# A change to a kernel

A Trainium2 kernel in raw Bass. Each change is traced through the code before it is run; then its result is given, and at the end why.

## The inputs

From the reference program:

~~~python
D_MODEL = 1024
BATCH = 1
SEQ = 256
DEPTH = 1
DEC_BATCH = 1
DEC_SEQ = 1024
PAST_LEN = 128
A_HEADS = 8
A_HEAD_DIM = 64
A_WIDTH = A_HEADS * A_HEAD_DIM
A_CONV = 5
A_CHUNK = 64
B_GROUPS = ((128, 1), (512, 4), (2048, 16))
B_HEADS_PER_GROUP = 4
B_HEADS = B_HEADS_PER_GROUP * len(B_GROUPS)
B_HEAD_DIM = 64
B_WIDTH = B_HEADS * B_HEAD_DIM
B_OUT_WIDTH = B_HEADS_PER_GROUP * B_HEAD_DIM
B_BLOCK = 64
N_EXPERTS = 16
D_EXPERT = 1024
CAPACITY_FACTOR = 2
EPS = 1e-6
NEG = -1e30
SPLIT_POINTS = (3 * A_WIDTH,
                4 * A_WIDTH,
                4 * A_WIDTH + 2 * A_HEADS,
                4 * A_WIDTH + 4 * A_HEADS,
                4 * A_WIDTH + 4 * A_HEADS + 3 * B_WIDTH)
IN_WIDTH = 4 * A_WIDTH + 4 * A_HEADS + 3 * B_WIDTH + 2 * D_MODEL
kernel_name = "hybrid_deltanet_dilated_attn_ec_moe_encoder"
_drawn_inputs = setup_inputs
def setup_inputs(seed: int = 0) -> dict:
    key = jax.random.key(seed)
    ks = jax.random.split(key, 20)
    f32 = jnp.float32
    nrm = lambda k, shape, scale: jax.random.normal(k, shape, f32) * scale
    dt0 = jnp.exp(jax.random.uniform(ks[6], (DEPTH, 2, A_HEADS), f32, math.log(1e-3), math.log(1e-1)))
    return {
        "x_prompt": nrm(ks[0], (BATCH, SEQ, D_MODEL), 1.0),
        "x_sample": nrm(ks[1], (DEC_BATCH, DEC_SEQ, D_MODEL), 1.0),
        "norm_mix": 1.0 + nrm(ks[2], (DEPTH, D_MODEL), 0.02),
        "w_in": nrm(ks[3], (DEPTH, D_MODEL, IN_WIDTH), D_MODEL ** -0.5),
        "conv_w": nrm(ks[4], (DEPTH, A_CONV, 3 * A_WIDTH), A_CONV ** -0.5),
        "a_log": jnp.log(jax.random.uniform(ks[5], (DEPTH, 2, A_HEADS), f32, 1.0, 16.0)),
        "dt_bias": dt0 + jnp.log(-jnp.expm1(-dt0)),
        "a_norm": 1.0 + nrm(ks[7], (DEPTH, A_HEAD_DIM), 0.02),
        "w_proj_a": nrm(ks[8], (DEPTH, A_WIDTH, D_MODEL), A_WIDTH ** -0.5),
        "w_proj_b": nrm(ks[9], (DEPTH, B_OUT_WIDTH, D_MODEL), B_OUT_WIDTH ** -0.5),
        "w_out": nrm(ks[10], (DEPTH, D_MODEL, D_MODEL), D_MODEL ** -0.5),
        "norm_ffn": 1.0 + nrm(ks[11], (DEPTH, D_MODEL), 0.02),
        "w_router": nrm(ks[12], (DEPTH, D_MODEL, N_EXPERTS), D_MODEL ** -0.5),
        "w_gate": nrm(ks[13], (DEPTH, N_EXPERTS, D_MODEL, D_EXPERT), D_MODEL ** -0.5),
        "w_up": nrm(ks[14], (DEPTH, N_EXPERTS, D_MODEL, D_EXPERT), D_MODEL ** -0.5),
        "w_down": nrm(ks[15], (DEPTH, N_EXPERTS, D_EXPERT, D_MODEL), D_EXPERT ** -0.5),
        "norm_final": 1.0 + nrm(ks[16], (D_MODEL,), 0.02),
    }
def setup_inputs(seed=0):
    import zlib
    import numpy as np
    out = dict(_drawn_inputs(seed))
    spreads = {}
    factors = {'norm_mix': 2.969, 'a_norm': 4.656, 'norm_ffn': 3.375, 'norm_final': 2.861}
    for name, (base, spread) in spreads.items():
        noise = np.random.default_rng([zlib.crc32(name.encode()), seed]).standard_normal(out[name].shape)
        drawn = base * np.exp(spread * noise) if base else spread * noise
        out[name] = __import__('jax').numpy.asarray(drawn.astype(out[name].dtype))
    for name, factor in factors.items():
        out[name] = (out[name] * factor).astype(out[name].dtype)
    return out
~~~

## The kernel

This version passes the check below. Parts that the changes do not touch are left out, as marked.

~~~python
from contextlib import ExitStack, contextmanager
from dataclasses import dataclass
import numpy as np
import concourse.bass as bass
from concourse import mybir
ALU = mybir.AluOpType
ACT = mybir.ActivationFunctionType
F32 = mybir.dt.float32
U32 = mybir.dt.uint32
AX = mybir.AxisListType
P = 128
D = 1024
KT = D // P
TS, TP = 1024, 256
T = TS + TP
NT = T // P
# ... lines 17 to 20 left out
A_TILES = 12
TOK_COLS = 3360
TOK_BLOCK = 336
TOK_BLOCKS = TOK_COLS // TOK_BLOCK
@contextmanager
def signals(nc):
    held = []
    def signal(name):
        held.append(nc.alloc_semaphore(name))
# ... lines 30 to 33 left out
HEADS, HD = 8, 64
CH = 64
STEPS = T // CH
# ... lines 37 to 55 left out
        sb = lambda n, s, d=F32: ctx.enter_context(nc.sbuf_tensor(n, s, d))
        ps = lambda n, s: ctx.enter_context(nc.psum_tensor(n, s, F32))
        sem = ctx.enter_context(signals(nc))
# ... lines 59 to 140 left out
GROUPS = (1, 4, 16)
def phase_channels(nc, io, dr, nT, nT_lo, ident):
    with ExitStack() as ctx:
        sb = lambda n, s, d=F32: ctx.enter_context(nc.sbuf_tensor(n, s, d))
        ps = lambda n, s: ctx.enter_context(nc.psum_tensor(n, s, F32))
        sem = ctx.enter_context(signals(nc))
# ... lines 147 to 150 left out
        power = sb("ch_power", [P, A_TILES])
        headsum = sb("ch_headsum", [P, P])
# ... lines 153 to 186 left out
        with nc.Block() as block:
            @block.sync
            def _(sp):
# ... lines 190 to 198 left out
                def store(c, b):
                    sp.wait_ge(kn_done, c + 1)
                    for h in range(2):
                        part = slice(HD * h, HD * h + HD)
                        for lo, hi, at in ((0, S_STEPS, 0), (S_STEPS, STEPS, GAP - T)):
                            dst = dr["qkv_ch"][lo:hi, :, bass.ds(2 * c + h, 1), :].rearrange("n d h t -> d (n h) t")
                            sp.dma_start(dst, kn[part, b, lo * CH + at:hi * CH + at].rearrange("p (n t) -> p n t", t=CH)).then_inc(kn_out[b], 16)
# ... lines 206 to 215 left out
            def _(pool):
# ... lines 217 to 220 left out
                def store(c, b, i):
                    pool.wait_ge(tok_done, 3 * c + 3)
                    pool.dma_start(dr["qkv_tok"][:, bass.ds(c * P, P)].rearrange("(t p) c -> p t c", p=P), tok[:, b]).then_inc(tok_out[b], 16)
# ... lines 224 to 282 left out
            def _(act):
# ... lines 284 to 325 left out
                def permute(c, b, dilation, j):
# ... lines 327 to 330 left out
                    length = (TS if j < 2 else TP) // dilation
# ... lines 332 to 351 left out
            def _(dve):
# ... lines 353 to 366 left out
                def convolve(c, b):
# ... lines 368 to 370 left out
                    for j in range(CONV):
# ... lines 372 to 374 left out
                        else:
                            dve.wait_ge(conv_step, CONV * c + j)
                            dve.scalar_tensor_tensor(out=conv[:], in0=raw[:, b, j:j + GAP], scalar=tap, in1=conv[:],
                                                     op0=ALU.mult, op1=ALU.add).then_inc(conv_step, 1)
# ... lines 379 to 390 left out
GH = 4
WIN = 2 * P
OUT_W = GH * HD + 2 * GH
V_ROWS = QK_COLS
UNIT_HEADS = [2 * (s % 2) + s // 2 for s in range(GH)]
LOADED_AHEAD = 3
UNITS = 3 * NT
ORDER = (*range(TS // P, NT), *range(TS // P))
V_RING = 5
V_BLOCKS = NT + 2
def v_blocks(n):
    low = n if ORDER[n] >= TS // P else n + 1
    return low, low + 1
def bias_of(t, g):
# ... lines 405 to 411 stand in the diff
        sem = ctx.enter_context(signals(nc))
# ... lines 413 to 419 stand in the diff
        negmax = sb("at_negmax", [P, 2, GH])
        stage = sb("at_stage", [P, LOADED_AHEAD, 3, OUT_W])
# ... lines 422 to 431 stand in the diff
        max_done = sem("at_max_done")
        neg_done = sem("at_neg_done")
        exp_done = sem("at_exp_done")
# ... lines 435 to 439 left out
        def places_of(t):
            tile = ORDER[t]
            prompt = tile >= TS // P
# ... lines 443 to 445 left out
            for g, f in enumerate(GROUPS):
                length = n // f
                rows = dr["att_out"][first:first + n, g * OUT_W:(g + 1) * OUT_W].rearrange("(t f) c -> f t c", f=f)
                if length >= P:
                    phase, at = (tile * P) // length, (tile * P) % length
                    out.append((rows[phase, at:at + P, :], (slice(0, P), g)))
                else:
                    for x in range(P // length):
                        out.append((rows[tile * (P // length) + x], (slice(x * length, (x + 1) * length), g)))
# ... lines 455 to 480 stand in the diff
                def store(t):
                    for rows, part in places_of(t):
                        sp.wait_ge(row_done, 3 * t + part[1] + 1)
                        sp.dma_start(rows, stage[part[0], t % LOADED_AHEAD, part[1], :]).then_inc(stored[t % LOADED_AHEAD], 16)
                for t in range(NT):
# ... lines 486 to 501 stand in the diff
                def score(u):
                    t, g = u // 3, u % 3
                    b = t % LOADED_AHEAD
                    pe.wait_ge(qk_loaded[b][g], 32 * (t // LOADED_AHEAD + 1))
                    if u >= 2:
                        pe.wait_ge(biased, u - 1)
                    for h in range(GH):
                        rows = slice(HD * (h % 2), HD * (h % 2) + HD)
# ... lines 510 to 520 left out
                def weigh(u):
# ... lines 522 to 525 left out
                    blocks = v_blocks(t)
# ... lines 527 to 544 left out
            def _(act):
                def rows_out(u):
                    t, g = u // 3, u % 3
                    act.wait_ge(weighed, u + 1)
                    act.copy(stage[:, t % LOADED_AHEAD, g, 0:GH * HD], values[:, u % 2, 0:GH * HD]).then_inc(row_done, 1)
# ... lines 550 to 554 left out
                def exponentials(u):
                    t, g = u // 3, u % 3
                    b = t % LOADED_AHEAD
# ... lines 558 to 560 left out
                    act.activation(negmax[:, u % 2, :], stage[:, b, g, GH * HD:GH * HD + GH], ACT.Copy, scale=-1.0).then_inc(neg_done, 1)
                    act.wait_ge(neg_done, u + 1)
                    if u >= 3:
                        act.wait_ge(turned_done, u - 2)
                    for slot, h in enumerate(UNIT_HEADS):
# ... lines 566 to 571 stand in the diff
                    if 0 <= u - 2 < UNITS:
                        turned_out(u - 2)
                    if u < UNITS:
                        exponentials(u)
            @block.vector
            def _(dve):
                def maxima(u):
# ... lines 579 to 590 stand in the diff
                    top = stage[:, b, g, GH * HD:GH * HD + GH]
                    dve.tensor_reduce(top.rearrange("p (j r) -> p r j", r=2), s[:, u % 2].rearrange("p (r j) c -> p r j c", r=2), AX.X, ALU.max).then_inc(max_done, 1)
                def turned_out(u):
                    dve.wait_ge(turned_done, u + 1)
# ... lines 595 to 597 left out
                for u in range(UNITS + 2):
                    if u < UNITS:
                        maxima(u)
# ... lines 601 to 623 stand in the diff
    return s, (S_STEPS + STEPS if prompt else S_STEPS) - 1 - s
def bc_head(a, n=HD):
    return a.unsqueeze(2).to_broadcast([P, NH, n])
BETA_AT, ALPHA_AT, V_AT, Z_AT, GATE_AT = 0, 16, 32, 800, 1312
COLS = 5 * HEADS
GROUP_COUNT = TOK_BLOCKS * NT
def step_at(s):
    return 21 + 15 * s // 4
def phase_tokens(nc, io, dr, nT, nT_lo, ident):
    with ExitStack() as ctx:
        sb = lambda n, s, d=F32: ctx.enter_context(nc.sbuf_tensor(n, s, d))
        ps = lambda n, s: ctx.enter_context(nc.psum_tensor(n, s, F32))
        sem = ctx.enter_context(signals(nc))
# ... lines 637 to 641 left out
        stage = sb("tk_stage", [P, 2, NT, TOK_BLOCK])
        bias = sb("dc_bias", [P, 2, HEADS])
        rate = sb("dc_rate", [P, 2, HEADS])
        tri = sb("dc_tri", [P, 3, P])
# ... lines 646 to 653 left out
        rows = sb("sc_rows", [P, 2, 2 * NH, CH])
        cols = sb("sc_cols", [P, 2, 5, NH])
# ... lines 656 to 658 left out
        causal = sb("sc_causal", [P, CH])
        own = sb("sc_own", [P, CH // BLK])
# ... lines 661 to 668 left out
        stored = [sem(f"tk_stored{b}") for b in range(2)]
        mm_done = sem("tk_mm_done")
        copied = {0: sem("tk_copied_act"), 1: sem("tk_copied_dve")}
# ... lines 672 to 680 left out
        qk_loaded = [sem(f"sc_qk_loaded{b}") for b in range(2)]
# ... lines 682 to 688 left out
        decay_done = sem("sc_decay_done")
        bdecay_done = sem("sc_bdecay_done")
        qt_done = sem("sc_qt_done")
# ... lines 692 to 697 stand in the diff
        halves = (slice(0, HD), slice(HD, P))
        def chunks_of(s):
            return places(s, s >= S_STEPS)
# ... lines 701 to 703 left out
        with nc.Block() as block:
            @block.sync
            def _(sp):
                def load_weights(c):
                    if c >= 1:
# ... lines 709 to 714 stand in the diff
                def store_decay():
                    sp.wait_ge(a_step, 9)
                    sp.dma_start(dr["cols"].rearrange("(t p) c -> p t c", p=P), dcols[:].rearrange("p t d k h -> p t (d k h)")).then_inc(dc_out, 16)
# ... lines 718 to 720 left out
                def load_step(s):
                    b = s % 2
                    if s == 0:
                        sp.wait_ge(dc_out, 48)
                    if s >= 2:
                        sp.wait_ge(prod_done, s - 1)
                        sp.wait_ge(qt_done, s - 1)
                        sp.wait_ge(growth_done, s - 1)
                        sp.wait_ge(bdecay_done, s - 1)
                    for d, chunk in enumerate(chunks_of(s)):
                        half = halves[d]
                        sp.dma_start(rows[half, b], dr["rows"][d, chunk:chunk + 1].rearrange("n r t -> (n r) t").partition_broadcast(HD)).then_inc(rows_loaded[b], 16)
                        sp.dma_start(cols[half, b].rearrange("p k h -> p (k h)"), dr["cols"][chunk * CH:chunk * CH + CH, COLS * d:COLS * d + COLS]).then_inc(rows_loaded[b], 16)
                        sp.dma_start(qk[half, b], dr["qkv_ch"][chunk, :, 0:2 * NH, :]).then_inc(qk_loaded[b], 16)
# ... lines 735 to 744 left out
                sp.dma_start(bias[:].rearrange("p d h -> p (d h)"), io["dt_bias"].partition_broadcast(P)).then_inc(dc_loaded, 16)
                sp.dma_start(rate[:].rearrange("p d h -> p (d h)"), io["a_log"].partition_broadcast(P)).then_inc(dc_loaded, 16)
                sp.dma_start(tri[:], io["tri"]).then_inc(dc_loaded, 16)
                sp.dma_start(causal[:], io["causal"]).then_inc(const_in, 16)
                sp.dma_start(own[:], io["own_block"]).then_inc(const_in, 16)
                for n in SLOTS_N:
# ... lines 751 to 757 stand in the diff
                    for s in due(n, -2):
# ... lines 759 to 766 stand in the diff
            def _(pool):
                pool.memset(zero, 0.0).then_inc(zeroed, 1)
                pool.wait_ge(zeroed, 1)
                for r in (0, PAD + TS, 2 * PAD + TS + TP):
                    pool.dma_start(dr["v_att"][:, r:r + PAD, :].rearrange("g p c -> p g c"), zero).then_inc(pads_built, 16)
                pool.wait_ge(stored[0], 32)
                pool.wait_ge(stored[1], 16)
                for g_, f in enumerate(GROUPS):
                    for base, at, length in ((PAD, 0, TS), (2 * PAD + TS, TS, TP)):
# ... lines 776 to 781 left out
            def _(pe):
                def multiply(n):
# ... lines 784 to 787 left out
                    if n >= BANKS:
                        pe.wait_ge(copied[t % 2], n // 2 - 1)
# ... lines 790 to 877 left out
            def _(dve):
# ... lines 879 to 954 left out
                def diagonal(s, done):
                    b = s % 2
                    blocks = laq[:, b, 0].rearrange("p h (k c) -> p h k c", c=BLK)
# ... lines 958 to 987 left out
INV_P = 80
AT_ONCE = 3
def transfers(count, r):
    return len(range(r, count, AT_ONCE))
PROBLEMS = NH
def inversion(nc, io, dr, sem, spare):
    pairs = [spare[0:INV_P, n:n + 2].rearrange("p s k c -> p s (k c)") for n in range(0, HELD, 2)]
# ... lines 995 to 1001 stand in the diff
    out = [sem(f"iv_out{r}") for r in range(AT_ONCE)]
# ... lines 1003 to 1021 stand in the diff
                m = BLK - 1 - n if d == 0 else n
                rows, known = (slice(0, m), slice(m, BLK)) if d == 0 else (slice(m + 1, BLK), slice(0, m + 1))
                shape = [INV_P, PROBLEMS, BLK - 1 - n, n + 1]
                t = term[:, d, 0:shape[1] * shape[2] * shape[3]].rearrange("p (q r c) -> p q r c", q=shape[1], r=shape[2])
                if n:
                    engine.wait_ge(rows_done, 2 * (n - 1) + d + 1)
                engine.tensor_tensor(t, over(u, d, slice(None), rows)[:, :, :, m].unsqueeze(3).to_broadcast(shape), over(x, d, known, slice(m, m + 1))[:, :, 0].unsqueeze(2).to_broadcast(shape),
                                     ALU.mult).then_inc(terms_done, 1)
                updates.append((over(x, d, known, rows), t))
            for d, (dst, t) in enumerate(updates):
                engine.wait_ge(terms_done, 2 * n + d + 1)
                engine.tensor_tensor(dst, dst, t, ALU.add).then_inc(rows_done, 1)
        engine.wait_ge(rows_done, 2 * (BLK - 1))
        for d in range(2):
            engine.tensor_copy(xt[:, d], x[:, d].rearrange("p r q c -> p c q r")).then_inc(turned, 1)
        engine.wait_ge(turned, 2)
        for form, src in ((0, xt), (1, x)):
            for n, (d, k, rows) in enumerate(parts):
                n += form * len(parts)
                if n >= AT_ONCE:
                    engine.wait_ge(out[n % AT_ONCE], 16 * (n // AT_ONCE))
# ... lines 1043 to 1049 stand in the diff
        body(c, c % RING, c // RING, False)
    with engine.Fori(1, S_STEPS // RING) as i:
        for b in range(RING):
            body(RING * i + b, b, i, False)
    for c in range(S_STEPS, STEPS):
        body(c, c % RING, c // RING, True)
LOADED_EARLY = 2
# ... lines 1057 to 1065 stand in the diff
        tok = chunk * CH
        engine.dma_start(kv[half].rearrange("p k h c -> p (k h c)"), dr["qkv_tok"][bass.ds(tok, CH), NH * HD:]).then_inc(loaded, 16)
        engine.dma_start(cols[half].rearrange("p k h -> p (k h)"), dr["cols"][bass.ds(tok, CH), COLS * d:COLS * d + COLS]).then_inc(loaded, 16)
@dataclass
class EarlyLoads:
    la: list
    blk: list
    kv: list
    cols: list
    masks: tuple
    const_in: object
    loaded: list
    def start(self, engine, io, dr):
# ... lines 1079 to 1085 stand in the diff
    masks = sb("dl_mask16", [P, CH]), sb("dl_mask32", [P, CH]), sb("dl_spread", [P, CH]), sb("dl_eye64", [P, HD])
    return EarlyLoads(**of, masks=masks, const_in=nc.alloc_semaphore("dl_const_in"), loaded=[nc.alloc_semaphore(f"dl_loaded{b}") for b in range(LOADED_EARLY)])
def phase_delta(nc, io, dr, begun, load_ahead):
    with ExitStack() as ctx:
        sb = lambda n, s, d=F32: ctx.enter_context(nc.sbuf_tensor(n, s, d))
        ps = lambda n, s: ctx.enter_context(nc.psum_tensor(n, s, F32))
        sem = ctx.enter_context(signals(nc))
        la = [*begun.la, *(sb(f"dl_la{r}", DELTA_SHAPES["la"]) for r in range(LOADED_EARLY, RING))]
        blk = [*begun.blk, *(sb(f"dl_blk{r}", DELTA_SHAPES["blk"]) for r in range(LOADED_EARLY, RING))]
        kv = [*begun.kv, *(sb(f"dl_kv{r}", DELTA_SHAPES["kv"]) for r in range(LOADED_EARLY, RING))]
        cols = [*begun.cols, *(sb(f"dl_cols{r}", DELTA_SHAPES["cols"]) for r in range(LOADED_EARLY, RING))]
# ... lines 1097 to 1108 left out
        mask16, mask32, spread, eye64 = begun.masks
# ... lines 1110 to 1115 left out
        loaded = [*begun.loaded, *(sem(f"dl_loaded{b}") for b in range(LOADED_EARLY, RING))]
        stored = [sem(f"dl_stored{b}") for b in range(2)]
# ... lines 1118 to 1126 left out
        with nc.Block() as block:
            @block.sync
            def _(sp):
                def load(s, b, i, prompt):
                    if early(s, LOADED_EARLY):
# ... lines 1132 to 1138 stand in the diff
                        sp.dma_start(dr["o_delta"][d, bass.ds(chunk * CH, CH), :], ostage[HD * d:HD * d + HD, b % 2].rearrange("p h c -> p (h c)")).then_inc(stored[b % 2], 16)
                def turn(s, b, i, prompt):
                    load(s, b, i, prompt)
                    if isinstance(s, int) and s == S_STEPS:
                        load_ahead(sp)
                    if not early(s, 3):
                        store(s - 3, b + 1, prompt and s - 3 >= S_STEPS)
# ... lines 1146 to 1148 left out
                for b in range(2):
                    sp.wait_ge(stored[b], 32 * STEPS // 2)
            @block.gpsimd
            def _(pool):
                pool.wait_ge(const_in, 64)
                def prepare(s, b, i, prompt):
                    pool.wait_ge(loaded[b], 16 * LOADS * (i + 1))
                    if not early(s, RING):
                        pool.wait_ge(os_done, s - RING + 1)
                    for form, dst, ready in ((0, x, x_ready), (1, xt, xt_ready)):
                        pool.tensor_tensor(dst[:, b].rearrange("p h (k c) -> p h k c", c=BLK), blk[b][:, form].unsqueeze(2).to_broadcast([P, NH, CH // BLK, BLK]),
                                           spread[:].rearrange("p (k c) -> p k c", c=BLK).unsqueeze(1).to_broadcast([P, NH, CH // BLK, BLK]), ALU.mult).then_inc(ready, 1)
                    pool.tensor_tensor(bg[:, b], cols[b][:, 0, :], cols[b][:, 1, :], ALU.mult).then_inc(bg_done, 1)
                    pool.tensor_tensor(rhs[:, b, :, 0, :], kv[b][:, 1], bc_head(cols[b][:, 0, :]), ALU.mult)
                    pool.wait_ge(bg_done, s + 1)
                    pool.tensor_tensor(rhs[:, b, :, 1, :], kv[b][:, 0], bc_head(bg[:, b]), ALU.mult).then_inc(rhs_ready, 1)
                    pool.tensor_tensor(la[b][:, KD], kv[b][:, 0], bc_head(cols[b][:, 2, :]), ALU.mult)
                    pool.tensor_tensor(ei[:, b], eye64[:].unsqueeze(1).to_broadcast([P, NH, HD]), bc_head(cols[b][:, 3, :]), ALU.mult).then_inc(prepared, 1)
# ... lines 1167 to 1286 left out
            def _(dve):
# ... lines 1288 to 1304 left out
                def carried(s, b):
# ... lines 1306 to 1309 left out
                    dve.tensor_tensor(paired(qeb[:]), paired(la[b][:, QT]), mq[:, :, :, 0, :], ALU.subtract).then_inc(mq_out, 1)
# ... lines 1311 to 1323 left out
def delta_constants():
    i = np.arange(P)
    d, r, c = (i[:, None] // CH), i[:, None] % CH, np.arange(CH)[None]
    causal = np.where(np.where(d == 0, c >= r, c <= r), 0.0, -1e30)
    own = r // BLK == np.arange(CH // BLK)[None]
    def below(n):
        pair = r // (2 * n) == c // (2 * n)
        fwd = pair & (d == 0) & (r % (2 * n) >= n) & (c % (2 * n) < n)
# ... lines 1332 to 1339 stand in the diff
HALF = 512
MIXER_WEIGHTS = 4
def shared_weights(nc, ctx, io):
    held = ctx.enter_context(nc.sbuf_tensor("weights", [P, HELD, KT, PIECE], F32))
    wide = [held[:, n:n + 2].rearrange("p s k c -> p (s k c)").rearrange("p (k c) -> p k c", c=D) for n in range(0, HELD, 2)]
    mixer = wide[0], wide[1][:, 0:2], wide[2:]
    mixer_ready = nc.alloc_semaphore("mixer_weights_ready")
    w_loaded = [nc.alloc_semaphore(f"expert_weights_{n}_loaded") for n in range(HELD)]
    def load_mixer(engine):
        rows = lambda w: w.rearrange("(k p) c -> p k c", p=P)
        for dst, src in ((mixer[0], rows(io["w_proj_a"])), (mixer[1], rows(io["w_proj_b"])),
                         (mixer[2][0], rows(io["w_out"])[:, 0:4]), (mixer[2][1], rows(io["w_out"])[:, 4:])):
            engine.dma_start(dst, src).then_inc(mixer_ready, 16)
    def load_expert(engine):
        for n in range(HELD):
            engine.dma_start(held[:, n], io["w_expert"][0, n]).then_inc(w_loaded[n], 16)
# ... lines 1356 to 1360 left out
def phase_merge(nc, io, dr, ident, weights, weights_ready, load_ahead):
    with ExitStack() as ctx:
        sb = lambda n, s, d=F32: ctx.enter_context(nc.sbuf_tensor(n, s, d))
        ps = lambda n, s: ctx.enter_context(nc.psum_tensor(n, s, F32))
        sem = ctx.enter_context(signals(nc))
# ... lines 1366 to 1403 left out
        S = {n: sem(f"mg_{n}") for n in (
            "osum", "sq", "sumsq", "ln_on", "rstd_on", "on1", "on2", "silu", "on_done", "m1", "m2", "dm", "eatt", "ed", "den", "rden", "wgt", "wv", "ob_done",
            "sig", "on_turned", "on_t", "y_done", "ga", "gb", "mixed", "mix_turned", "mix_t", "out_done", "x2", "sqx", "ln_x", "rstd_x", "hn", "hn_turned", "hn_t",
            "logits", "lmax", "lneg", "lexp", "lrec", "aff", "sample_turned", "prompt_turned", "afft", "merge", "const", "eps")}
# ... lines 1408 to 1415 left out
        with nc.Block() as block:
# ... lines 1417 to 1613 left out
            def _(dve):
# ... lines 1615 to 1619 left out
                def gated(t, h):
                    b, cols, n = t % 2, slice(h * 512, h * 512 + 512), 2 * t + h + 1
# ... lines 1622 to 1661 left out
                def residual(t, h):
                    b, cols = t % 2, slice(h * 512, h * 512 + 512)
# ... lines 1664 to 1697 left out
                    afft_step(dve.tensor_copy(afft[HALVES["prompt"], 0:TP], y[HALVES["prompt"], 1, 0:TP]))
                def eight_best(r):
                    rows = slice(0, 32 + EXPERTS) if r < ROUNDS - PROMPT_ROUNDS else slice(0, 64 + EXPERTS)
                    cols = slice(8 * r, 8 * r + 8)
# ... lines 1702 to 1737 left out
                dve.tensor_scalar(idx[HALVES["prompt"], CAP_S - CAP_P:], idx[HALVES["prompt"], CAP_S - CAP_P:], TS, None, ALU.add)
# ... lines 1739 to 1753 left out
PIECE = 2 * P
PIECES = [(kind, j) for j in range(4) for kind in ("gate", "up")] + [("down", j) for j in range(4)]
NP = len(PIECES)
HELD = 8
# ... lines 1758 to 1761 left out
        sb = lambda n, s, d=F32: ctx.enter_context(nc.sbuf_tensor(n, s, d))
        ps = lambda n, s: ctx.enter_context(nc.psum_tensor(n, s, F32))
        sem = ctx.enter_context(signals(nc))
# ... lines 1765 to 2124 left out
def phase_final(nc, io, dr, y):
    with ExitStack() as ctx:
        sb = lambda n, s, d=F32: ctx.enter_context(nc.sbuf_tensor(n, s, d))
        sem = ctx.enter_context(signals(nc))
# ... lines 2129 to 2132 left out
        loaded = [sem("fn_loaded_a"), sem("fn_loaded_b")]
        gain_in = sem("fn_gain_in")
        sumsq, mean_done, inv_done, rstd_done, y_done, out = (sem(f"fn_{n}") for n in ("sumsq", "mean", "inv", "rstd", "y", "out"))
        H = NT // 2
        tiles = lambda a, h: a[h * H * P:(h + 1) * H * P].rearrange("(t p) c -> p t c", p=P)
        with nc.Block() as block:
# ... lines 2139 to 2159 left out
            def _(dve):
                dve.wait_ge(gain_in, 16)
                for h in range(2):
                    cols = slice(h * H, h * H + H)
                    dve.wait_ge(sumsq, H * (h + 1))
                    dve.tensor_scalar(ss[:, 1, cols], ss[:, 0, cols], 1.0 / D, EPS, ALU.mult, ALU.add).then_inc(mean_done, 1)
                    dve.wait_ge(mean_done, h + 1)
                    dve.reciprocal(ss[:, 1, cols], ss[:, 1, cols]).then_inc(inv_done, 1)
                    dve.wait_ge(rstd_done, h + 1)
                    for t in range(h * H, h * H + H):
                        dve.scalar_tensor_tensor(out=xall[:, t, :], in0=xall[:, t, :], scalar=ss[:, 2, t:t + 1], in1=gain[:], op0=ALU.mult, op1=ALU.mult).then_inc(y_done, 1)
def layer(nc, io, y):
    dram = lambda n, s, d=F32: nc.dram_tensor(n, s, d, kind="Internal").ap()
    dr = dict(
        qkv_ch=dram("qkv_ch", [STEPS, HD, A_TILES * P // HD, CH]), qkv_tok=dram("qkv_tok", [T, A_TILES * P]),
        qk_att=dram("qk_att", [A_TILES * P, QK_COLS]), proj_tok=dram("proj_tok", [T, TOK_COLS]),
        cols=dram("cols", [T, 2 * COLS]), rows=dram("rows", [2, STEPS, 2 * HEADS, CH]),
# ... lines 2177 to 2181 left out
    with nc.sbuf_tensor("identity", [P, P], F32) as ident:
        with nc.sbuf_tensor("normed", [P, KT, T], F32R) as normed, nc.sbuf_tensor("normed_rest", [P, KT, T], F32R) as normed_lo:
            phase_norm(nc, io, normed, normed_lo, ident)
            phase_channels(nc, io, dr, normed, normed_lo, ident)
            phase_tokens(nc, io, dr, normed, normed_lo, ident)
        with ExitStack() as ctx:
# ... lines 2188 to 2194 stand in the diff
        phase_final(nc, io, dr, y)
def constants():
    i = np.arange(P)
    same = i[:, None] // CH == i[None] // CH
    tri = np.stack([same & (i[:, None] <= i[None]), same & (i[:, None] >= i[None]), same], 1)
# ... lines 2200 to 2206 stand in the diff
    w_in = a["w_in"][0]
    qkv_a = A_TILES * P
    qk_b = 2 * 3 * GH * HD
    z_at, z_end = qkv_a, qkv_a + TOK_COLS - (3 * GH * HD + 2 * D)
    v_at, gate_at = z_end + qk_b, z_end + qk_b + 3 * GH * HD
    return dict(
        x=np.concatenate([a["x_sample"][0], a["x_prompt"][0]]),
        norm_mix=a["norm_mix"], norm_ffn=a["norm_ffn"], norm_final=a["norm_final"].reshape(1, D), a_norm=a["a_norm"],
        w_ch=tiled(np.concatenate([w_in[:, :qkv_a], w_in[:, z_end:z_end + qk_b]], 1), P),
# ... lines 2216 to 2221 left out
def kernel(**inputs):
# ... lines 2223 to 2226 left out
    io = {n[3:]: nc.dram_tensor(n, a.shape, mybir.dt.from_np(a.dtype), kind="ExternalInput").ap() for n, a in arrays.items()}
# ... lines 2228 to 2231 left out
~~~

## The check

Each version is built for the chip and then run in the instruction-level simulator with its race detector on. The run must end, and the outputs must be finite and agree with the reference within bounds. A version can fail by a data race, a semaphore race, a deadlock, NaN or inf, wrong values, a read of memory that it has not written, or a refusal by the build. The simulator fills memory that was never written with NaN and refuses most reads of bytes that still belong to an earlier tile.

## Change 1, to the kernel above

~~~diff
--- before.py
+++ after.py
@@ -405,7 +405,7 @@
     if t >= TS // P:
         return (0 if t == TS // P else 2, 6, 7)[g]
     return ((0 if t == 0 else 2 if t == TS // P - 1 else 1), 3 + t % 2, 5)[g]
-def phase_attention(nc, io, dr, ident, spare, delta_loads):
+def phase_attention(nc, io, dr, ident, spare, begun):
     with ExitStack() as ctx:
         sb = lambda n, s, d=F32: ctx.enter_context(nc.sbuf_tensor(n, s, d))
         ps = lambda n, s: ctx.enter_context(nc.psum_tensor(n, s, F32))
@@ -413,7 +413,8 @@
         q = sb("at_q", [P, LOADED_AHEAD, 3, 2, P])
         k = sb("at_k", [P, LOADED_AHEAD, 3, 2, WIN])
         v = sb("at_v", [P, V_RING, 3, GH * HD])
-        bias = sb("at_bias", [P, BIASES, GH * WIN])
+        distance = spare[:, HELD - 1].rearrange("p k c -> p (k c)").rearrange("p (n c) -> p n c", n=BIASES)
+        bias = sb("at_bias", [P, BIASES, GH, WIN])
         s = sb("at_s", [P, 2, GH, WIN])
         p = sb("at_p", [P, 3, GH, WIN])
         pt = sb("at_pt", [P, 2, 2, GH, P])
@@ -422,10 +423,12 @@
         scores = ps("at_scores", [P, 2, 2, 2, WIN])
         turned = ps("at_turned", [P, 2, GH, P])
         values = ps("at_values", [P, 2, 512])
-        invert, blocks_out = inversion(nc, io, dr, sem, spare)
+        identities, invert, blocks_out = inversion(nc, io, dr, sem, spare)
         qk_loaded = [[sem(f"at_qk_loaded{b}_{g}") for g in range(3)] for b in range(LOADED_AHEAD)]
         v_loaded = [sem(f"at_v_loaded{r}") for r in range(V_RING)]
-        bias_loaded = [sem(f"at_bias_loaded{n}") for n in range(BIASES)]
+        distance_loaded = [sem(f"at_distance_loaded{n}") for n in range(BIASES)]
+        bias_act = [sem(f"at_bias_act{n}") for n in range(BIASES)]
+        bias_pool = [sem(f"at_bias_pool{n}") for n in range(BIASES)]
         stored = [sem(f"at_stored{b}") for b in range(LOADED_AHEAD)]
         scored = sem("at_scored")
         biased = sem("at_biased")
@@ -455,26 +458,31 @@
             return out
         def stores_before(t):
             return sum(16 * len(places_of(x)) for x in range(t % LOADED_AHEAD, t, LOADED_AHEAD))
+        FIRST_TABLES = [bias_of(ORDER[0], g) for g in range(3)]
+        OTHER_TABLES = []
+        for tile in ORDER:
+            for g in range(3):
+                if bias_of(tile, g) not in FIRST_TABLES + OTHER_TABLES:
+                    OTHER_TABLES.append(bias_of(tile, g))
         with nc.Block() as block:
             @block.sync
             def _(sp):
                 rows = dr["qk_att"].rearrange("(s g p) c -> p s g c", s=2, p=P)
                 vrows = dr["v_att"].rearrange("g r c -> r g c")
-                first_use = {}
-                for t in range(NT):
-                    for g in range(3):
-                        first_use.setdefault(bias_of(ORDER[t], g), (t, g))
                 def load(t):
                     b, tile = t % LOADED_AHEAD, ORDER[t]
                     if t >= LOADED_AHEAD:
                         sp.wait_ge(weighed, 3 * (t - LOADED_AHEAD + 1))
                     q0 = P * tile + PAD + (PAD if tile >= TS // P else 0)
                     for g in range(3):
-                        for n in range(BIASES):
-                            if first_use[n] == (t, g):
-                                sp.dma_start(bias[:, n], io["att_bias"][n]).then_inc(bias_loaded[n], 16)
+                        if t == 0:
+                            n = FIRST_TABLES[g]
+                            sp.dma_start(distance[:, n], io["att_distance"][n]).then_inc(distance_loaded[n], 16)
                         sp.dma_start(q[:, b, g], rows[:, 0, 2 * g:2 * g + 2, q0:q0 + P]).then_inc(qk_loaded[b][g], 16)
                         sp.dma_start(k[:, b, g], rows[:, 1, 2 * g:2 * g + 2, q0 - PAD:q0 - PAD + WIN]).then_inc(qk_loaded[b][g], 16)
+                    if t == 0:
+                        for n in OTHER_TABLES:
+                            sp.dma_start(distance[:, n], io["att_distance"][n]).then_inc(distance_loaded[n], 16)
                     for h, m in enumerate(v_blocks(t)):
                         if t == 0 or m > v_blocks(t - 1)[1]:
                             sp.dma_start(v[:, m % V_RING], vrows[q0 - PAD + h * P:q0 - PAD + h * P + P]).then_inc(v_loaded[m % V_RING], 16)
@@ -486,16 +494,28 @@
                     load(t)
                     if t >= LOADED_AHEAD:
                         store(t - LOADED_AHEAD)
-                for stored_part, count in blocks_out:
-                    sp.wait_ge(stored_part, count)
-                delta_loads(sp)
-                for t in range(NT - LOADED_AHEAD, NT):
-                    store(t)
+                store(NT - 3)
+                begun.start(sp, io, dr)
+                store(NT - 2)
+                for blocks_stored, count in blocks_out:
+                    sp.wait_ge(blocks_stored, count)
+                begun.blocks(sp, dr)
+                store(NT - 1)
                 for t in range(NT, NT + LOADED_AHEAD):
                     sp.wait_ge(stored[t % LOADED_AHEAD], stores_before(t))
             @block.gpsimd
             def _(pool):
-                pool.wait_ge(qk_loaded[0][2], 32)
+                identities(pool)
+                for n in FIRST_TABLES:
+                    pool.wait_ge(distance_loaded[n], 16)
+                    for slot in range(2, GH):
+                        pool.tensor_scalar(bias[:, n, slot, :], distance[:, n], -slope_of(n, slot), None, ALU.mult).then_inc(bias_pool[n], 1)
+                for n in OTHER_TABLES:
+                    pool.wait_ge(distance_loaded[n], 16)
+                    for slot in range(GH):
+                        pool.tensor_scalar(bias[:, n, slot, :], distance[:, n], -slope_of(n, slot), None, ALU.mult).then_inc(bias_pool[n], 1)
+                for n in FIRST_TABLES:
+                    pool.wait_ge(bias_act[n], 2)
                 invert(pool)
             @block.tensor
             def _(pe):
@@ -566,6 +586,10 @@
                         e = act.activation(p[:, u % 3, slot, :], s[:, u % 2, slot, :], ACT.Exp, bias=negmax[:, u % 2, h:h + 1],
                                            accum_out=stage[:, b, g, GH * HD + GH + h:GH * HD + GH + h + 1])
                     e.then_inc(exp_done, 1)
+                for n in FIRST_TABLES:
+                    act.wait_ge(distance_loaded[n], 16)
+                    for slot in range(2):
+                        act.activation(bias[:, n, slot, :], distance[:, n], ACT.Copy, scale=-slope_of(n, slot)).then_inc(bias_act[n], 1)
                 for u in range(UNITS + 3):
                     if 0 <= u - 3:
                         rows_out(u - 3)
@@ -579,12 +603,16 @@
                     t, g = u // 3, u % 3
                     b = t % LOADED_AHEAD
                     n = bias_of(ORDER[t], g)
-                    dve.wait_ge(bias_loaded[n], 16)
+                    if n in FIRST_TABLES:
+                        dve.wait_ge(bias_act[n], 2)
+                        dve.wait_ge(bias_pool[n], GH - 2)
+                    else:
+                        dve.wait_ge(bias_pool[n], GH)
                     dve.wait_ge(scored, u + 1)
                     if u >= 2:
                         dve.wait_ge(exp_done, u - 1)
                     dve.scalar_tensor_tensor(out=s[:, u % 2].rearrange("p h c -> p (h c)"), in0=scores[:, u % 2].rearrange("p a j c -> p (a j c)"), scalar=HD ** -0.5,
-                                             in1=bias[:, n], op0=ALU.mult, op1=ALU.add).then_inc(biased, 1)
+                                             in1=bias[:, n].rearrange("p h c -> p (h c)"), op0=ALU.mult, op1=ALU.add).then_inc(biased, 1)
                     dve.wait_ge(biased, u + 1)
                     if g == 0 and t >= LOADED_AHEAD:
                         dve.wait_ge(stored[b], stores_before(t))
@@ -601,23 +629,23 @@
                     if 0 <= u - 2:
                         turned_out(u - 2)
 BIASES = 8
-def attention_bias():
-    slopes = (2.0 ** (-8.0 * np.arange(1, 13) / 12)).astype(np.float32)
-    out = np.full((NT, P, 3, GH, WIN), -1e30, np.float32)
+PICKED = ((0, 0), (1, 0), (TS // P - 1, 0), (0, 1), (1, 1), (0, 2), (TS // P, 1), (TS // P, 2))
+SLOPES = [float(x) for x in (2.0 ** (-8.0 * np.arange(1, 13) / 12)).astype(np.float32)]
+def slope_of(n, slot):
+    return SLOPES[PICKED[n][1] * GH + UNIT_HEADS[slot]]
+def attention_distances():
     qi = np.arange(P)[:, None]
     delta = np.arange(WIN)[None, :] - PAD - qi
-    for t in range(NT):
+    out = []
+    for t, g in PICKED:
         n, tile = (TS, t) if t < TS // P else (TP, t - TS // P)
-        for g, f in enumerate(GROUPS):
-            length = n // f
-            qpos = tile * P + qi
-            kpos = qpos + delta
-            valid = (np.abs(delta) <= 64) & (kpos >= 0) & (kpos < n) & (kpos // length == qpos // length)
-            for slot, h in enumerate(UNIT_HEADS):
-                b = -slopes[g * GH + h] * (np.abs(delta) * f).astype(np.float32)
-                out[t, :, g, slot, :] = np.where(valid, b, np.float32(-1e30))
-    picked = ((0, 0), (1, 0), (TS // P - 1, 0), (0, 1), (1, 1), (0, 2), (TS // P, 1), (TS // P, 2))
-    return np.stack([out[t, :, g] for t, g in picked]).reshape(BIASES, P, GH * WIN)
+        f = GROUPS[g]
+        length = n // f
+        qpos = tile * P + qi
+        kpos = qpos + delta
+        valid = (np.abs(delta) <= 64) & (kpos >= 0) & (kpos < n) & (kpos // length == qpos // length)
+        out.append(np.where(valid, (np.abs(delta) * f).astype(np.float32), np.float32(1e33)))
+    return np.stack(out)
 BLK = 16
 NH = HEADS
 def places(s, prompt):
@@ -692,6 +720,7 @@
         at_done = sem("sc_at_done")
         lt_done = sem("sc_lt_done")
         diag_done = sem("sc_diag_done")
+        last_stored = sem("tk_last_stored")
         bc = lambda a: a.rearrange("p d h -> p (d h)").unsqueeze(1).to_broadcast([P, NT, 2 * HEADS])
         flat = lambda a: a.rearrange("p t d h -> p t (d h)")
         ba = stage[:, 0, :, BETA_AT:BETA_AT + 4 * HEADS].rearrange("p t (k h) -> p t k h", k=4)
@@ -709,6 +738,13 @@
                         sp.wait_ge(w_split, PARTS * c)
                     sp.dma_start(wbuf[:], io["w_tok"][c]).then_inc(w_ready, 16)
                 def store_block(c):
+                    if c == TOK_BLOCKS - 1:
+                        for pair in range(NT // 2):
+                            for parity in range(2):
+                                sp.wait_ge(copied[parity], NT // 2 * c + pair + 1)
+                            rows = slice(2 * pair * P, 2 * (pair + 1) * P)
+                            sp.dma_start(dr["proj_tok"][rows, c * TOK_BLOCK:].rearrange("(t p) c -> p t c", p=P), stage[:, c % 2, 2 * pair:2 * pair + 2]).then_inc(last_stored, 16)
+                        return
                     for parity in range(2):
                         sp.wait_ge(copied[parity], NT // 2 * (c + 1))
                     sp.dma_start(dr["proj_tok"][:, c * TOK_BLOCK:(c + 1) * TOK_BLOCK].rearrange("(t p) c -> p t c", p=P), stage[:, c % 2]).then_inc(stored[c % 2], 16)
@@ -751,7 +787,7 @@
                     c, t = n // NT, n % NT
                     if t == 8 and c + 2 < TOK_BLOCKS:
                         load_weights(c + 2)
-                    if t == 1 and c >= 1:
+                    if t == 1 and 1 <= c < TOK_BLOCKS:
                         store_block(c - 1)
                     if n == 18:
                         store_decay()
@@ -759,8 +795,11 @@
                         load_step(s)
                     for s in due(n, 3):
                         store_step(s)
+                store_block(TOK_BLOCKS - 1)
                 for b in range(2):
-                    sp.wait_ge(stored[b], 16 * TOK_BLOCKS // 2)
+                    sp.wait_ge(stored[b], 16 * len(range(b, TOK_BLOCKS - 1, 2)))
+                sp.wait_ge(last_stored, 16 * NT // 2)
+                for b in range(2):
                     sp.wait_ge(laq_stored[b], 16 * STEPS // 2)
                     sp.wait_ge(diag_stored[b], 16 * STEPS // 2)
             @block.gpsimd
@@ -995,7 +1034,7 @@
     u, x, xt = (a.rearrange("p d (r q c) -> p d r q c", r=BLK, q=PROBLEMS) for a in pairs[:3])
     term = pairs[3]
     loaded = [sem(f"iv_loaded{r}") for r in range(AT_ONCE)]
-    negated = sem("iv_negated")
+    cleared, diagonal_set = sem("iv_cleared"), sem("iv_diagonal_set")
     terms_done = sem("iv_terms_done")
     rows_done = sem("iv_rows_done")
     turned = sem("iv_turned")
@@ -1003,19 +1042,19 @@
     parts = [(d, k, slice(STEPS * k, STEPS * k + STEPS)) for d in range(2) for k in range(CH // BLK)]
     blocks_of = lambda a, d, k: a.rearrange("s (d k r) c -> s d k (r c)", d=2, k=CH // BLK)[:, d, k]
     over = lambda a, d, cols, rows: a[:, d, rows, :, cols].rearrange("p r q c -> p q r c")
+    def identities(engine):
+        engine.memset(x[:], 0.0).then_inc(cleared, 1)
+        engine.wait_ge(cleared, 1)
+        for r in range(BLK):
+            engine.memset(x[:, :, r, :, r], 1.0).then_inc(diagonal_set, 1)
     def program(engine):
         for n, (d, k, rows) in enumerate(parts):
             if n >= AT_ONCE:
                 engine.wait_ge(loaded[n % AT_ONCE], 16 * (n // AT_ONCE))
             engine.dma_start(u[rows, d].rearrange("p r q c -> p (r q c)"), blocks_of(dr["diag"], d, k)).then_inc(loaded[n % AT_ONCE], 16)
-        for d in range(2):
-            n = len(parts) + d
-            engine.wait_ge(loaded[n % AT_ONCE], 16 * (n // AT_ONCE))
-            engine.dma_start(x[:, d].rearrange("p r q c -> p (r q c)"), io["blk_ident"].partition_broadcast(INV_P)).then_inc(loaded[n % AT_ONCE], 16)
+        engine.wait_ge(diagonal_set, BLK)
         for r in range(AT_ONCE):
-            engine.wait_ge(loaded[r], 16 * transfers(len(parts) + 2, r))
-        engine.tensor_scalar(u[:], u[:], -1.0, None, ALU.mult).then_inc(negated, 1)
-        engine.wait_ge(negated, 1)
+            engine.wait_ge(loaded[r], 16 * transfers(len(parts), r))
         for n in range(BLK - 1):
             updates = []
             for d in range(2):
@@ -1043,7 +1082,7 @@
                 engine.dma_start(blocks_of(dr["blocks"][form], d, k), src[rows, d].rearrange("p r q c -> p (r q c)")).then_inc(out[n % AT_ONCE], 16)
         for r in range(AT_ONCE):
             engine.wait_ge(out[r], 16 * transfers(2 * len(parts), r))
-    return program, [(out[r], 16 * transfers(2 * len(parts), r)) for r in range(AT_ONCE)]
+    return identities, program, [(out[r], 16 * transfers(2 * len(parts), r)) for r in range(AT_ONCE)]
 RING = 4
 def ring_steps(engine, body):
     for c in range(RING):
@@ -1057,9 +1096,10 @@
 LOADS = 7
 LT, AT, QT, KD = range(4)
 DELTA_SHAPES = dict(la=[P, 4, NH, CH], blk=[P, 2, NH, BLK], kv=[P, 2, NH, HD], cols=[P, 5, NH])
-def load_step(engine, dr, la, blk, kv, cols, loaded, s, prompt):
+def load_blocks(engine, dr, blk, loaded, s):
     for form in range(2):
         engine.dma_start(blk[:, form].rearrange("p h c -> p (h c)"), dr["blocks"][form, bass.ds(s, 1)].rearrange("s r c -> (s r) c")).then_inc(loaded, 16)
+def load_step(engine, dr, la, kv, cols, loaded, s, prompt):
     engine.dma_start(la[:, 0:3].rearrange("p k h c -> p (k h c)"), dr["laq"][bass.ds(s, 1)].rearrange("a p c -> (a p) c")).then_inc(loaded, 16)
     for d, chunk in enumerate(places(s, prompt)):
         half = slice(HD * d, HD * d + HD)
@@ -1079,7 +1119,10 @@
         for dst, name in zip(self.masks, ("mask16", "mask32", "spread", "eye64")):
             engine.dma_start(dst[:], io[name]).then_inc(self.const_in, 16)
         for s in range(LOADED_EARLY):
-            load_step(engine, dr, self.la[s], self.blk[s], self.kv[s], self.cols[s], self.loaded[s], s, False)
+            load_step(engine, dr, self.la[s], self.kv[s], self.cols[s], self.loaded[s], s, False)
+    def blocks(self, engine, dr):
+        for s in range(LOADED_EARLY):
+            load_blocks(engine, dr, self.blk[s], self.loaded[s], s)
 def early_loads(nc, ctx):
     sb = lambda n, shape: ctx.enter_context(nc.sbuf_tensor(n, shape, F32))
     of = {n: [sb(f"dl_{n}{r}", shape) for r in range(LOADED_EARLY)] for n, shape in DELTA_SHAPES.items()}
@@ -1132,7 +1175,8 @@
                         return
                     if not early(s, RING):
                         sp.wait_ge(os_done, s - RING + 1)
-                    load_step(sp, dr, la[b], blk[b], kv[b], cols[b], loaded[b], s, prompt)
+                    load_blocks(sp, dr, blk[b], loaded[b], s)
+                    load_step(sp, dr, la[b], kv[b], cols[b], loaded[b], s, prompt)
                 def store(s, b, prompt):
                     sp.wait_ge(o_out, s + 1)
                     for d, chunk in enumerate(places(s, prompt)):
@@ -1332,8 +1376,8 @@
         bwd = pair & (d == 1) & (r % (2 * n) < n) & (c % (2 * n) >= n)
         return -(fwd | bwd).astype(np.float32)
     f = lambda a: np.ascontiguousarray(a, np.float32)
-    return dict(causal=f(causal), own_block=f(own), mask16=f(below(16)), mask32=f(below(32)), spread=f(r // BLK == c // BLK),
-                eye64=f(r == c), blk_ident=f(np.broadcast_to(np.eye(BLK)[:, None, :], (BLK, PROBLEMS, BLK)).reshape(1, -1)))
+    return dict(causal=f(causal), own_block=f(-own.astype(np.float32)), mask16=f(below(16)), mask32=f(below(32)), spread=f(r // BLK == c // BLK),
+                eye64=f(r == c))
 EXPERTS = 16
 CAP_S, CAP_P = 2 * TS // EXPERTS, 2 * TP // EXPERTS
 SLOTS = CAP_S + CAP_P
@@ -2188,7 +2232,7 @@
             mixer, mixer_ready, load_mixer, held, w_loaded, load_expert = shared_weights(nc, ctx, io)
             with ExitStack() as delta_ctx:
                 begun = early_loads(nc, delta_ctx)
-                phase_attention(nc, io, dr, ident, held, lambda engine: begun.start(engine, io, dr))
+                phase_attention(nc, io, dr, ident, held, begun)
                 phase_delta(nc, io, dr, begun, load_mixer)
             phase_merge(nc, io, dr, ident, mixer, mixer_ready, load_expert)
             phase_experts(nc, io, dr, ident, held, w_loaded)
@@ -2200,7 +2244,7 @@
     power = np.zeros((P, A_TILES))
     power[:, :2 * NH * HD // P] = -0.5
     f = lambda a: np.ascontiguousarray(a, np.float32)
-    return dict(ident=f(np.eye(P)), tri=f(tri), norm_power=f(power), headsum=f(same), att_bias=attention_bias(), **delta_constants())
+    return dict(ident=f(np.eye(P)), tri=f(tri), norm_power=f(power), headsum=f(same), att_distance=f(attention_distances()), **delta_constants())
 def laid_out(inputs):
     a = {n: np.asarray(v) for n, v in inputs.items()}
     tiled = lambda w, width: np.ascontiguousarray(w.reshape(KT, P, -1, width).transpose(2, 1, 0, 3))
~~~

### Trace

1. The hunks, in order.
   - `phase_attention` takes `begun`. `distance` is a view of `spare[:, 7]`, `bias` becomes [P, 8, 4, 256], and the semaphores `distance_loaded`, `bias_act` and `bias_pool` replace `bias_loaded`.
   - FIRST_TABLES and OTHER_TABLES are added, and sync loads distances into `distance`.
   - The sync tail becomes store, start, store, blocks wait, blocks load, store.
   - Pool runs `identities`, builds tables, waits on `bias_act`, then inverts. Its old wait on `qk_loaded[0][2]` goes.
   - ACT builds slots 0 and 1 of the first tables. DVE waits on the new semaphores.
   - The host builds distances, not biases.
   - `phase_tokens` stores block 9 in five pairs on `last_stored`, and the final counts change.
   - `inversion` builds the identity by memset and drops the negation.
   - `load_blocks` is split out of `load_step`, and `own_block` is negated on the host.

2. Shapes. `held` is [P, 8, 8, 256], so slot 7 holds 2048 floats per partition. `"p (n c) -> p n c", n=BIASES` gives [P, 8, 256]. `io["att_distance"][n]` is [128, 256], which fits. `bias` keeps 8·1024 floats, so SBUF does not grow.

3. Tables. ORDER starts at tile 8, and `bias_of(8, g)` gives 0, 6, 7. Tile 9 adds 2, tile 0 adds 3 and 5, tile 1 adds 1 and 4. OTHER_TABLES is [2, 3, 5, 1, 4], so all eight are loaded at t == 0. Each `distance_loaded[n]` gets 16 once, and every reader waits for 16.

4. Does DVE see complete tables? For 0, 6 and 7, ACT writes `range(2)` with two increments and Pool writes `range(2, GH)` with two. DVE waits for `bias_act[n]` 2 and `bias_pool[n]` 2. For the other tables Pool writes four slots and DVE waits for 4. The first trip u = 0 uses table 0, u = 3 uses table 2, and t = 9 (tile 7) uses table 2 again. The counts match on each.

5. Values. `slope_of(n, slot)` takes group `PICKED[n][1]`. Tables 0–7 carry groups 0, 0, 0, 1, 1, 2, 1, 2, matching `bias_of` by g. Masked entries are 1e33 times a slope between 0.0039 and 0.63, so about -3.9e30 to -6.3e32: finite in fp32 and zero after Exp. Delta 0 is valid in each row, so the maximum is a real score.

6. Does anything else write slot 7 during attention? `pairs` starts at 0, 2, 4, 6, and `term = pairs[3]` is slots 6 and 7. `term[:, 1, ...]` therefore lands on `distance`, partitions 0–79. Its length is 8·(15-n)·(n+1), at most 8·8·8 = 512 floats at n = 7, so tables 0 and 1 are overwritten. Who still reads them?
   - ACT reads table 0 (with 6 and 7). Pool runs `pool.wait_ge(bias_act[n], 2)` for each before `invert(pool)`, so ACT is finished.
   - Pool's own reads of tables 0 and 1 precede the term writes in its queue. The Trainium skill describes the Pool queue as strict FIFO per core but warns that a Pool instruction is no barrier between cores. Here a core that overwrites partitions 16k..16k+15 is the same core that read them, so the warned case does not arise.
   - The DMA writes into slot 7 were waited for by Pool on all eight tables.

   The overlap is ordered.

7. Identity. `engine.memset(x[:], 0.0)` covers [80, 2, 16, 8, 16], the shape that the old `tensor_scalar(u[:], u[:], ...)` already used on Pool. `engine.wait_ge(cleared, 1)` orders the overwrite. Sixteen memsets `x[:, :, r, :, r]` set r == c, as the removed `blk_ident` did. `wait_ge(diagonal_set, BLK)` is 16 increments, before the first read of x. x is slots 2 and 3, apart from `distance`.

8. `loaded` counts. With 8 parts, `transfers(8, r)` is 3, 3, 2, so the waits are 48, 48, 32, and the identity DMAs that shared these semaphores are gone. Removed with the negation is only the `negated` wait. u now comes straight from DMAs that are waited for.

9. Sign. `own_block` is -1 inside the block and -0.0 elsewhere. It is loaded into `own`, and `diagonal` handles the extraction. Its deciding lines are left out. A masked multiply and sum would give exactly the negated block, replacing the old multiplication by -1. No printed line uses `own` or `dr["diag"]` for anything else.

10. Removed Pool wait on `qk_loaded[0][2]`. What did it protect? Pool in this phase touches u, x, xt, term, `distance` and `bias`, none loaded under that semaphore. `dr["diag"]` was complete, because `phase_tokens` still waits on `diag_stored`. It ordered no access of Pool's.

11. Sync tail. The loop stores tiles 0–6, then `store(7)`, `store(8)`, `store(9)`: all ten. The final `stores_before` waits still hold. `begun.start` now runs before the inversion ends, so does it read inverted blocks? `load_step` reads `laq`, `qkv_tok` and `cols`, all from earlier phases. Only `begun.blocks` reads `dr["blocks"]`, after waits of 96, 80, 80 on `out`, which are the totals for 16 transfers.

12. `dl_loaded` totals. Per step `load_step` issues 1 + 2 + 2 = 5 and `load_blocks` 2, so LOADS = 7 holds and `prepare` waits for 112. In the delta phase both calls come after the same `os_done` wait. The module-level `load_step` call sites that appear both match the new signature.

13. Token block 9. For pair i, sync waits for `copied[0]` and `copied[1]` at 45 + i + 1. Tile 2i is the (i+1)-th even copy of block 9 and tile 2i+1 the (i+1)-th odd one, so pair 0 needs 46 and pair 4 needs 50. This agrees with Pe's `n // 2 - 1`. Source [P, 2, 336] matches columns 3024 to 3360. Five stores give 80, and `16 * NT // 2` is 80.

14. Older blocks. `1 <= c < TOK_BLOCKS` stores 0–8 in the loop. `stored[0]` gets five (80) and `stored[1]` four (64), equal to `len(range(b, 9, 2))`. Pool's waits of 32 and 16 concern blocks 0, 1 and 2. Could the later block 9 store block anyone? Its stage half has no later block to reuse it, and the final wait covers it before the phase ends.

15. Deadlock. The distance loads precede any sync wait on `weighed`. ACT's tables need only those loads, Pool needs the loads and ACT, and DVE needs both. There is no cycle. Semaphores grow by about 18, and the printed lists stay modest against the 256 on the core, of which some are reserved.

16. Weighing. No fault was found. The riskiest new access is Pool's `term[:, 1]` over `distance` in slot 7. It is closed by `pool.wait_ge(bias_act[n], 2)` together with Pool's own per-core order. What remains uncertain is the unseen body of `diagonal`. The forecast is a pass.

Verdict before the run: it passes the check (chance of passing: 87 in 100).

### Result

The version failed with a data race.

~~~text
RaceCondition: Single-core race (core 0)
WRITE(weights) without proper synchronization with prior op READ(weights) which is Pool instruction #62, but this WRITE is only synchronized with Pool instructions through #59.
Prior Instruction I-6435 :  PL TensorScalarPtr out=[dt.float32@at_bias_set+768:[[8192, 128], [1, 256]]] in=[dt.float32@weights_set+14336:[[16384, 128], [1, 256]], -0.15749013423919678] op0=AluOpType.mult reverse0=False op1=AluOpType.bypass reverse1=False apply_transpose=False is_tensor_scalar_addr=False is_scalar_tensor_tensor=False is_tensor_tensor_scan=False negate_second_output=False  update:S[at_bias_pool0]++1
Current Instruction I-6488 :  PL TensorTensor out=[dt.float32@weights_set+14336:[[16384, 80], [1, 120]]] in=[dt.float32@weights_set+2176:[[16384, 80], [16, 8], [128, 15]], dt.float32@weights_set+6144:[[16384, 80], [16, 8], [0, 15], [1, 1]]] op=AluOpType.mult  update:S[iv_terms_done]++1
~~~

## Trying a fix

The message, whole, names two Pool instructions. The prior READ, #62, builds slot 3 of table 0: it writes `at_bias_set+768`, reads `weights_set+14336` (7·2048, slot 7) and raises `bias_pool[0]`. The current WRITE is the first `term[:, 1]` product, 8·15·1 = 120 floats at that address. Its synchronisation reaches only #59, likely the last identity memset, counted by `wait_ge(diagonal_set, BLK)`. The added wait on `bias_act` covers ACT's reads; none covers Pool's. The change set this off by placing `distance` in slot 7, and per-core order does not satisfy the check. From n = 2 the term passes 256 floats, so table 1 has the same slip. Pool must wait on its own completed reads before `invert(pool)`. Waiting for all `bias_pool` totals there keeps the layout.

~~~diff
--- before.py
+++ after.py
@@ -517,4 +517,7 @@
                 for n in FIRST_TABLES:
                     pool.wait_ge(bias_act[n], 2)
+                    pool.wait_ge(bias_pool[n], GH - 2)
+                for n in OTHER_TABLES:
+                    pool.wait_ge(bias_pool[n], GH)
                 invert(pool)
             @block.tensor
~~~

Every Pool read of `distance` raises `bias_pool`, and the new waits use the exact totals: 2 for tables 0, 6 and 7, and 4 for the other five. All increments precede the waits in Pool's program, and the loads behind them need nothing from Pool, so no deadlock follows. No space or semaphore is added. The remaining risk is a fault that this race hid, chiefly in the unprinted body of `diagonal` or in the new token store. Chance of passing: 88 in 100.

The patched version passed the check.

The pass confirms that waits on Pool's own `bias_pool` increments close the reported race; the patched version was not run on a chip. The patch cures the fault and keeps all of change 1. The try was wrong that table 1 has the same slip. `term[:, 1]` reaches table 1 only from n = 2, and by then Pool has waited on `rows_done`, raised by Pool instructions that stand after every table build; the message counts such coverage as "through" an instruction. Only the write at n = 0, 120 floats inside table 0, had no covering wait. The patch therefore orders more than needed, since the other seven tables are also waited for. A wait on `bias_pool[0]` alone was not tried. By the argument on the chip below, the added order is needed by the check and not by the chip.

## Why change 1 failed

The deciding rule is the race detector's: when two Pool compute instructions touch the same bytes and one writes, a semaphore wait or an explicit drain must cover the earlier one's completion, and their order in the queue does not count. Before change 1 the tables were loaded by DMA straight into `bias`, a tensor of its own, so nothing in attention read slot 7 before `term` wrote it and no such wait was needed.

On a chip, not run, only the checker should object. Both operands start at partition 0, so the same Q7 core reads and later writes each partition, and by the Trainium skill's account of Pool dispatch a core starts its next instruction after finishing its share of the current one.

The trace in hindsight. Step 6 went wrong. It found the overlap of `term[:, 1, ...]` with tables 0 and 1, then closed it with "Pool's own reads of tables 0 and 1 precede the term writes in its queue" and the per-core order. The core argument is sound for these operands. What went unchecked is whether the race detector accepts that order without a semaphore.

The printed code shows its demand being met elsewhere. `identities` puts `engine.wait_ge(cleared, 1)` between two Pool memsets, and `prepare` has `pool.wait_ge(bg_done, s + 1)` between two Pool products. The failing version had no wait on `bias_pool` before `invert(pool)`; the patched version has one for each table. Step 6 quotes `pool.wait_ge(bias_act[n], 2)`, which covers only ACT's reads.

Step 16 named this very access as the riskiest and repeated the same closing. Its doubt went to the unseen body of `diagonal`, which the patched version left as it was. The counts of steps 4 and 8 hold.

To carry over. When a change lends a scratch region that a later Pool stage overwrites, check for a semaphore wait or an explicit drain that covers Pool's own earlier reads, as well as a wait that covers other engines' reads; the same-core order of the Q7 cores does not satisfy the race detector. The wait may be on the reads' own increments or on one that a later Pool compute instruction raises, as `rows_done` does for table 1.
